# A change to a kernel

A Trainium2 kernel in raw Bass. Each change is traced through the code before it is run; then its result is given, and at the end why.

## The inputs

From the reference program:

~~~python
D_MODEL = 1024
BATCH = 1
SEQ = 256
DEPTH = 2
DEC_BATCH = 8
DEC_SEQ = 8
PAST_LEN = 2048
PAGE_SIZE = 128
SSD_HEAD_DIM = 64
SSD_WIDTH = D_MODEL
SSD_HEADS = SSD_WIDTH // SSD_HEAD_DIM
SSD_GROUPS = 2
SSD_STATE = 128
CONV_WIDTH = 4
CONV_DIM = SSD_WIDTH + 2 * SSD_GROUPS * SSD_STATE
SSD_CHUNK = 128
RET_HEADS = 4
RET_WIDTH = D_MODEL
RET_V_DIM = RET_WIDTH // RET_HEADS
RET_QK_DIM = RET_V_DIM // 2
RET_CHUNK = 128
ROPE_BASE = 10000.0
MIX_WIDTH = SSD_WIDTH + RET_WIDTH
IN_SIZES = (SSD_WIDTH, CONV_DIM, SSD_HEADS, RET_HEADS * RET_QK_DIM, RET_HEADS * RET_QK_DIM, RET_WIDTH, RET_WIDTH)
IN_DIM = SSD_WIDTH + CONV_DIM + SSD_HEADS + 2 * RET_HEADS * RET_QK_DIM + 2 * RET_WIDTH
N_MEM = 256
XA_HEADS = 4
XA_HEAD_DIM = D_MODEL // XA_HEADS
N_EGROUPS = 4
EXPERTS_PER_GROUP = 4
N_EXPERTS = N_EGROUPS * EXPERTS_PER_GROUP
TOP_K = 2
EXPERT_FF = D_MODEL // 2
RMS_EPS = 1e-6
kernel_name = 'hymba_ssd_retention_hmoe_decode_step'
~~~

The reference program's inputs, by name, type and shape:

~~~text
x_prompt: float32 [1, 256, 1024]
x_sample: float32 [8, 8, 1024]
mem_prompt: float32 [1, 256, 1024]
state_ssm: float32 [2, 8, 16, 64, 128]
state_conv: float32 [2, 8, 3, 1536]
state_ret: float32 [2, 8, 4, 128, 256]
cache_mem_k: float32 [2, 8, 256, 4, 256]
cache_mem_v: float32 [2, 8, 256, 4, 256]
norm_mix: float32 [2, 1024]
w_in: float32 [2, 1024, 5648]
conv_w: float32 [2, 4, 1536]
conv_b: float32 [2, 1536]
dt_bias: float32 [2, 16]
a_log: float32 [2, 16]
d_skip: float32 [2, 16]
ssd_gain: float32 [2, 1024]
ret_gain: float32 [2, 1024]
w_out: float32 [2, 2048, 1024]
norm_mem: float32 [2, 1024]
w_mq: float32 [2, 1024, 1024]
w_mk: float32 [2, 1024, 1024]
w_mv: float32 [2, 1024, 1024]
w_mo: float32 [2, 1024, 1024]
norm_ffn: float32 [2, 1024]
w_rg: float32 [2, 1024, 4]
b_rg: float32 [2, 4]
w_re: float32 [2, 1024, 16]
b_re: float32 [2, 16]
w_gate: float32 [2, 16, 1024, 512]
w_up: float32 [2, 16, 1024, 512]
w_down: float32 [2, 16, 512, 1024]
norm_final: float32 [1024]
~~~

## The kernel

This version passes the check below. Parts that the changes do not touch are left out, as marked.

~~~python
from contextlib import ExitStack
import numpy as np
import concourse.bass as bass
from concourse import mybir
F32 = mybir.dt.float32
ACT = mybir.ActivationFunctionType
ALU = mybir.AluOpType
AX = mybir.AxisListType
P = 128
DEPTH = 2
D = 1024
KD = D // P
SEQ = 256
DB, DS = 8, 8
NS = DB * DS
T = SEQ + NS
PAST = 2048
H, HD, G, N = 16, 64, 2, 128
CW = 4
CC = 12
RH, DK, DV = 4, 128, 256
M = 256
XH = 4
EG, EPG = 4, 4
E = 16
FC = 4
EPS = 1e-6
ROPE_BASE = 10000.0
BANK = 512
TOK0 = [0, 128, 256]
TOKN = [128, 128, 64]
SLAB = KD * P
QUAD = 4 * SLAB
RING = 4
Q_V, Q_K, Q_Q, Q_XBC, Q_DT, Q_Z, Q_G = 0, 2, 3, 4, 7, 8, 10
Q_STATE = 12
Q_OUT = 16
Q_MK, Q_MV, Q_MQ = 20, 22, 24
Q_KC, Q_VC = 26, 30
Q_MO = 34
Q_MOE = 36
QUADS = Q_MOE + 3 * E
REVS = QUADS // RING
assert QUADS % RING == 0 and Q_MOE % RING == 0
XW = CW - 1 + SEQ + DB * (CW - 1 + DS)
XS0 = CW - 1 + SEQ
XOUT = XW - (CW - 1)
def layout_of(sizes):
    at, n = {}, 0
    for name, size in sizes:
        at[name] = n
        n += size
    return at, n
CONSTS = [("ident", P), ("ones", P), ("rot", P), ("cos", T), ("sin", T), ("causal", P), ("causal_s", NS),
          ("decay", RH * P), ("decay_s", RH * NS), ("qdecay", RH * P), ("qdecay_s", RH * NS),
          ("kend", RH), ("kend_s", RH), ("own", DB), ("restart", T), ("rank", EPG), ("eps", 1)]
CAT, CN = layout_of(CONSTS)
PARAMS = [("norm_mix", KD), ("norm_mem", KD), ("norm_ffn", KD), ("norm_final", KD), ("ssd_gain", KD),
          ("ret_gain", KD), ("d_skip", KD), ("conv_b", CC), ("conv_w", CC * CW), ("dt_bias", 1), ("a_log", 1),
          ("route_b", EG + E), ("route_w", KD * (EG + E))]
PAT, PN = layout_of(PARAMS)
def gammas():
    return 1.0 - 2.0 ** (-5.0 - np.arange(RH))
def constants():
    c = np.zeros((P, CN), np.float64)
    def put(name, a):
        c[:a.shape[0], CAT[name]:CAT[name] + a.shape[1]] = a
    put("ident", np.eye(P))
    put("ones", np.ones((P, P)))
    half = DK // 2
# ... lines 71 to 75 left out
    pos = np.concatenate([np.arange(SEQ), np.tile(PAST + np.arange(DS), DB)]).astype(np.float32)
    inv = (np.float32(ROPE_BASE) ** (-np.arange(half, dtype=np.float32) / np.float32(half))).astype(np.float32)
    ang = (pos[None, :] * inv[:, None]).astype(np.float32).astype(np.float64)
    put("cos", np.tile(np.cos(ang), (2, 1)))
    put("sin", np.tile(np.sin(ang), (2, 1)))
# ... lines 81 to 89 left out
    put("qdecay", np.tile(np.concatenate([np.exp((np.arange(P) + 1) * g) for g in lg])[None], (P, 1)))
    put("qdecay_s", np.tile(np.concatenate([np.exp((np.arange(NS) % DS + 1) * g) for g in lg])[None], (P, 1)))
# ... lines 92 to 96 left out
    put("restart", np.tile(start[None], (H, 1)))
    put("rank", np.tile(np.arange(EPG, 0, -1.0)[None], (P, 1)))
    put("eps", np.full((P, 1), EPS))
    return c.astype(np.float32)
def build(nc, stream, params, consts, x_in, mem_in, y_out, st_out, conv_out, mk_out, mv_out):
    with ExitStack() as ctx:
        def sb(name, *shape):
            return ctx.enter_context(nc.sbuf_tensor(name, [P, *shape], F32))
        def sem(name):
            return ctx.enter_context(nc.semaphore(name))
        ring = sb("ring", RING, QUAD)
# ... lines 108 to 112 left out
        work = sb("work", work_n)
# ... lines 114 to 126 left out
        psum = ctx.enter_context(nc.psum_tensor("psum", [P, 8, BANK], F32))
        def view(tensor, at, *shape):
            n = int(np.prod(shape))
            v = tensor[:, at:at + n]
            if len(shape) == 1:
                return v
            names = "abcd"[:len(shape)]
            return v.rearrange(f"p ({' '.join(names)}) -> p {' '.join(names)}",
                               **{k: s for k, s in zip(names, shape)})
# ... lines 136 to 165 left out
        gates_all = view(work, 0, E, T)
        silu_gate = view(work, 5120, 2, T)
        hidden = view(work, 5760, FC, T)
        gate_row = view(work, 7040, T)
        one_row = view(work, 7360, 2, T)
        logits = view(work, 8000, 3, EG + E)
        R0 = 8100
        gmax = view(work, R0, 3)
        gsel = view(work, R0 + 10, 3, EG)
# ... lines 175 to 178 left out
        e1 = view(work, R0 + 140, 3, EPG)
        e2 = view(work, R0 + 160, 3, EPG)
# ... lines 181 to 185 left out
        gates_tok = view(work, R0 + 240, 3, EG, EPG)
        def k_(name, n, rows_=P, at=0):
            return cst[0:rows_, CAT[name] + at:CAT[name] + at + n]
        ident, ones = k_("ident", P), k_("ones", P)
        s_const = sem("s_const")
        loaded = [sem(f"s_loaded{s}") for s in range(RING)]
        freed = [sem(f"s_freed{s}") for s in range(RING)]
# ... lines 193 to 229 left out
        s_store = [sem(f"s_store{i}") for i in range(2)]
# ... lines 231 to 242 left out
        s_mkstore = sem("s_mkstore")
        s_mvstore = sem("s_mvstore")
# ... lines 245 to 256 left out
        s_rv = sem("s_rv")
        s_ra = sem("s_ra")
        s_gt = sem("s_gt")
        s_grow = sem("s_grow")
        s_orow = sem("s_orow")
        s_gb = sem("s_gb")
        s_gbout = sem("s_gbout")
        s_gate = sem("s_gate")
        s_up = sem("s_up")
        s_sg = sem("s_sg")
        s_hid = sem("s_hid")
        s_down = sem("s_down")
        s_added = sem("s_added")
        s_tstore = sem("s_tstore")
        s_ystore = sem("s_ystore")
        block = ctx.enter_context(nc.Block())
        NNORM = 3
        gam = gammas()
        def quad(eng, L, q):
            eng.wait_ge(loaded[q % RING], 16 * (L * REVS + q // RING + 1))
            return ring[:, q % RING, :]
        def tok(t):
            return slice(TOK0[t], TOK0[t] + TOKN[t])
        def heads_of(t):
            hb = BANK // TOKN[t]
            return hb, H // hb
        @block.sync
        def _(sp):
            sp.dma_start(x[:], x_in).then_inc(s_const, 16)
            sp.dma_start(cst[:], consts).then_inc(s_const, 16)
            sp.dma_start(par[:], params.rearrange("l p n -> p l n")).then_inc(s_const, 16)
            for n in range(DEPTH * REVS):
                for s in range(RING):
                    if n >= 1:
                        sp.wait_ge(freed[s], n)
                    sp.dma_start(ring[:, s, :], stream[n * RING + s]).then_inc(loaded[s], 16)
        @block.tensor
        def _(pe):
            def sums(L, k):
                pe.wait_ge(s_sq, L * NNORM + k + 1)
                for j in range(KD):
                    mm = pe.matmul(psum[:, 7, 0:T], ones, h[:, j, :], start=(j == 0), stop=(j == KD - 1))
                mm.then_inc(s_sum, 1)
            def transposes(outs_ins):
                for o, i in outs_ins:
                    mm = pe.transpose(o, i, ident[0:i.shape[0], 0:i.shape[0]])
                return mm
# ... lines 304 to 339 left out
                def turn(group, n):
                    nonlocal nt
                    if nt >= 2:
                        pe.wait_ge(s_tout, L * 19 + nt - 1)
                    b = 6 + nt % 2
                    transposes([(psum[0:n, b, i * P:(i + 1) * P], src) for i, src in enumerate(group)])\
                        .then_inc(s_t, 1)
                    nt += 1
# ... lines 348 to 489 left out
            def attention(L):
# ... lines 491 to 576 left out
                for c in range(KD):
# ... lines 578 to 585 left out
                    if c % 4 == 3:
                        pe.drain().then_inc(freed[(Q_MO + c // 4) % RING], 1)
            def moe(L):
                sums(L, 2)
# ... lines 590 to 596 left out
                pe.wait_ge(s_rv, 2 * (L + 1))
                for t in range(3):
                    mm = pe.transpose(psum[0:E, 5, TOK0[t]:TOK0[t] + TOKN[t]],
                                      gates_tok[0:TOKN[t], t, :, :], ident[0:TOKN[t], 0:TOKN[t]])
                mm.then_inc(s_gt, 1)
                for e in range(E):
                    pe.wait_ge(s_orow, L * E + e + 1)
                    if e >= 2:
                        pe.wait_ge(s_gbout, L * E + e - 1)
                    pe.matmul(psum[:, 6 + e % 2, 0:T], ones[0:E, :], one_row[0:E, e % 2, :],
                              start=True, stop=True).then_inc(s_gb, 1)
                pe.wait_ge(s_gbout, (L + 1) * E)
                with pe.Fori(0, E // 4) as i4:
                    for u in range(4):
                        seen = L * E * 4 + i4 * 16 + u * 4
                        rev = L * REVS + Q_MOE // RING + i4 * 3
                        for q in range(2):
                            s, dr = (3 * u + q) % RING, (3 * u + q) // RING
                            pe.wait_ge(loaded[s], 16 * (rev + dr + 1))
                            w = ring[:, s, :]
                            for f in range(2 * q, 2 * q + 2):
                                if f >= 2:
                                    pe.wait_ge(s_sg, seen + f - 1)
                                for j in range(KD):
                                    a = (2 * (f % 2)) * SLAB + j * P
                                    mm = pe.matmul(psum[:, f % 2, 0:T], w[:, a:a + P], h[:, j, :],
                                                   start=(j == 0), stop=(j == KD - 1))
                                mm.then_inc(s_gate, 1)
                                if f >= 2:
                                    pe.wait_ge(s_hid, seen + f - 1)
                                for j in range(KD):
                                    a = (2 * (f % 2) + 1) * SLAB + j * P
                                    mm = pe.matmul(psum[:, 2 + f % 2, 0:T], w[:, a:a + P], h[:, j, :],
                                                   start=(j == 0), stop=(j == KD - 1))
                                mm.then_inc(s_up, 1)
                            pe.drain().then_inc(freed[s], 1)
                        s, dr = (3 * u + 2) % RING, (3 * u + 2) // RING
                        pe.wait_ge(loaded[s], 16 * (rev + dr + 1))
                        w = ring[:, s, :]
                        for f in range(FC):
                            pe.wait_ge(s_hid, seen + f + 1)
                            for j in range(4):
                                a = (j * FC + f) * P
                                mm = pe.matmul(psum[:, 4 + j, 0:T], w[:, a:a + P], hidden[:, f, :],
                                               start=(f == 0), stop=(f == FC - 1), skip_group_check=True)
                                if f == FC - 1:
                                    mm.then_inc(s_down, 1)
                        for j in range(4, KD):
                            pe.wait_ge(s_added, (seen * 2) + j - 3)
                            for f in range(FC):
                                a = (j * FC + f) * P
                                mm = pe.matmul(psum[:, j, 0:T], w[:, a:a + P], hidden[:, f, :],
                                               start=(f == 0), stop=(f == FC - 1))
                            mm.then_inc(s_down, 1)
                        pe.drain().then_inc(freed[s], 1)
            pe.wait_ge(s_const, 48)
            for L in range(DEPTH):
# ... lines 654 to 658 left out
        def _(act):
            def square(L, k):
                if L or k:
                    if k == 0:
                        act.wait_ge(s_added, L * E * KD)
                    else:
                        act.wait_ge(s_xadd, L * 16 + 8 * k)
                act.activation(h[:], x[:], ACT.Square).then_inc(s_sq, 1)
                act.wait_ge(s_sum, L * NNORM + k + 1)
                act.activation(rstd[:], psum[:, 7, 0:T], ACT.Ln, scale=1.0 / D, bias=k_("eps", 1))
                act.drain()
                act.activation(rstd[:], rstd[:], ACT.Exp, scale=-0.5).then_inc(s_rstd, 1)
# ... lines 671 to 674 left out
                def evac(dst, func=ACT.Copy, rows_=P):
                    nonlocal n_evac
                    act.wait_ge(s_proj, L * 45 + n_evac + 1)
                    act.activation(dst, psum[0:rows_, n_evac % 4, 0:T], func).then_inc(s_evac, 1)
                    n_evac += 1
                def turned(dst, n, width):
                    nonlocal nt
                    act.wait_ge(s_t, L * 19 + nt + 1)
                    act.activation(dst, psum[0:n, 6 + nt % 2, 0:width], ACT.Copy).then_inc(s_tout, 1)
                    nt += 1
# ... lines 685 to 783 left out
            def attention(L):
# ... lines 785 to 820 left out
                for j in range(KD):
                    act.wait_ge(s_xo, L * 9 + j + 1)
                    act.activation(h[:, j, 0:SEQ], psum[:, j % 4, 0:SEQ], ACT.Copy).then_inc(s_xoout, 1)
                act.wait_ge(s_xo, (L + 1) * 9)
                act.activation(h[:, :, SEQ:T], psum[:, 4, :].rearrange("p (c t) -> p c t", c=KD), ACT.Copy)\
                    .then_inc(s_xoout, 1)
            def moe(L):
                square(L, 2)
                act.wait_ge(s_rv, 2 * L + 1)
                act.activation(gtmp, gtmp, ACT.Exp)
                act.activation(mt, mt, ACT.Exp)
                act.drain().then_inc(s_ra, 1)
                act.wait_ge(s_gt, L + 1)
                act.activation(gate_row[0:E, :], psum[0:E, 5, 0:T], ACT.Copy).then_inc(s_grow, 1)
                for e in range(E):
                    act.wait_ge(s_gb, L * E + e + 1)
                    act.activation(gates_all[:, e, :], psum[:, 6 + e % 2, 0:T], ACT.Copy).then_inc(s_gbout, 1)
                with act.Fori(0, E // 4) as i4:
                    for u in range(4):
                        seen = L * E * 4 + i4 * 16 + u * 4
                        for f in range(FC):
                            act.wait_ge(s_gate, seen + f + 1)
                            if f >= 2:
                                act.wait_ge(s_hid, seen + f - 1)
                            act.activation(silu_gate[:, f % 2, :], psum[:, f % 2, 0:T], ACT.Silu).then_inc(s_sg, 1)
# ... lines 846 to 852 left out
        def _(dve):
            def normed(L, k, gain, dst=h):
                dve.wait_ge(s_rstd, L * NNORM + k + 1)
                for j in range(KD):
                    a = PAT[gain] + j
                    ins = dve.scalar_tensor_tensor(out=dst[:, j, :], in0=x[:, j, :], scalar=par[:, min(L, 1), a:a + 1],
                                                   in1=rstd[:], op0=ALU.mult, op1=ALU.mult)
                ins.then_inc(s_h, 1)
# ... lines 861 to 902 left out
                dve.tensor_tensor_scan(acum_row[0:H, :], k_("restart", T, H), d[1], 0.0, ALU.mult, ALU.add)\
# ... lines 904 to 1012 left out
                    dve.tensor_tensor(kt, kt, k_("kend" + sfx, RH, n).unsqueeze(2).broadcast_to([n, RH, DK]), ALU.mult)
# ... lines 1014 to 1094 left out
            def first_of(mask, vals, top, tmp):
                dve.tensor_tensor(mask, vals, top.unsqueeze(2).broadcast_to([P, 3, EPG]), ALU.is_equal)
                dve.drain()
                dve.tensor_tensor(mask, mask, k_("rank", EPG).unsqueeze(1).broadcast_to([P, 3, EPG]), ALU.mult)
                dve.drain()
                dve.tensor_reduce(tmp, mask, AX.X, ALU.max)
                dve.drain()
                dve.tensor_tensor(mask, mask, tmp.unsqueeze(2).broadcast_to([P, 3, EPG]), ALU.is_equal)
                dve.drain()
            def moe(L):
                normed(L, 2, "norm_ffn")
# ... lines 1106 to 1118 left out
                dve.tensor_tensor(gtmp, gl, gmax.unsqueeze(2).broadcast_to([P, 3, EG]), ALU.subtract)
# ... lines 1120 to 1128 left out
                dve.drain()
                dve.tensor_reduce(m1, el, AX.X, ALU.max)
# ... lines 1131 to 1137 left out
                dve.tensor_tensor(mt, m2, m1, ALU.subtract)
                dve.drain().then_inc(s_rv, 1)
                dve.wait_ge(s_ra, L + 1)
                dve.tensor_reduce(gden, gtmp, AX.X, ALU.add)
# ... lines 1142 to 1154 left out
                for t in range(3):
                    dve.tensor_tensor(gates_tok[:, t], gsel[:, t, :].unsqueeze(2).broadcast_to([P, EG, EPG]),
                                      e1[:, t, :].unsqueeze(1).broadcast_to([P, EG, EPG]), ALU.mult)
                dve.drain().then_inc(s_rv, 1)
                for i in range(2):
                    dve.wait_ge(s_store[i], 16 * (5 - i) * (L + 1))
                dve.wait_ge(s_tstore, 16 * (L + 1))
                dve.wait_ge(s_mkstore, 16 * (L + 1))
                dve.wait_ge(s_mvstore, 16 * (L + 1))
                dve.wait_ge(s_grow, L + 1)
                for e in range(E):
                    if e >= 2:
                        dve.wait_ge(s_gb, L * E + e - 1)
                    dve.tensor_scalar(one_row[0:E, e % 2, :], gate_row[0:E, :], ident[0:E, e:e + 1], None, ALU.mult)\
                        .then_inc(s_orow, 1)
                with dve.Fori(0, E // 4) as i4:
                    for u in range(4):
                        seen = L * E * 4 + i4 * 16 + u * 4
                        for f in range(FC):
                            dve.wait_ge(s_up, seen + f + 1)
                            dve.wait_ge(s_sg, seen + f + 1)
                            sg = silu_gate[:, f % 2, :]
                            dve.tensor_tensor(sg, sg, psum[:, 2 + f % 2, 0:T], ALU.mult)
                            dve.drain()
                            dve.tensor_tensor(hidden[:, f, :], sg, gates_all[:, i4 * 4 + u, :], ALU.mult)\
                                .then_inc(s_hid, 1)
                        for j in range(KD):
                            dve.wait_ge(s_down, seen * 2 + j + 1)
                            dve.tensor_tensor(x[:, j, :], x[:, j, :], psum[:, 4 + j % 4, 0:T], ALU.add)\
                                .then_inc(s_added, 1)
# ... lines 1185 to 1191 left out
        def _(pool):
            for L in range(DEPTH):
                pool.wait_ge(s_raw_free, L + 1)
                pool.dma_start(conv_out[L], conv_tail[:]).then_inc(s_tstore, 16)
                pool.wait_ge(s_csout, L * 2 + 2)
                pool.wait_ge(s_kvout, L * 2 + 2)
                pool.dma_start(st_out[L, 0], states_out[:, 0, :]).then_inc(s_store[0], 16)
                for b in range(DB):
                    pool.wait_ge(s_newst, L * DB + b + 1)
                    pool.dma_start(st_out[L, 1 + b], states_out[:, (b + 1) % 2, :]).then_inc(s_store[(b + 1) % 2], 16)
                pool.wait_ge(s_mix, L + 1)
                pool.dma_start(mem[:], mem_in).then_inc(s_mem, 16)
                pool.wait_ge(s_mkvout, L * 16 + 8)
                pool.dma_start(mk_out[L], k_mem[:]).then_inc(s_mkstore, 16)
                pool.wait_ge(s_mkvout, L * 16 + 16)
                pool.dma_start(mv_out[L], vt_mem[:]).then_inc(s_mvstore, 16)
            pool.wait_ge(s_h, DEPTH * NNORM + 1)
            pool.dma_start(y_out, h[:]).then_inc(s_ystore, 16)
            pool.wait_ge(s_ystore, 16)
            for i in range(2):
                pool.wait_ge(s_store[i], 16 * (5 - i) * DEPTH)
            pool.wait_ge(s_mkstore, 16 * DEPTH)
            pool.wait_ge(s_mvstore, 16 * DEPTH)
            pool.wait_ge(s_tstore, 16 * DEPTH)
def kernel(x_prompt, x_sample, mem_prompt, state_ssm, state_conv, state_ret, cache_mem_k, cache_mem_v,
# ... lines 1217 to 1222 left out
    def features(a):
        a = f(a)
        return np.moveaxis(a.reshape(*a.shape[:-2], a.shape[-2] // P, P, a.shape[-1]), -3, -2)
    def slabs(w):
        k, c = w.shape
        return w.reshape(k // P, P, c // P, P).transpose(2, 1, 0, 3)
    def quads(w):
        w = w.reshape(w.shape[0], P, -1)
        per = QUAD // w.shape[2]
        return w.reshape(-1, per, P, w.shape[2]).transpose(0, 2, 1, 3).reshape(-1, P, QUAD)
    w_in, w_out = f(w_in), f(w_out)
    w_gate, w_up, w_down = f(w_gate), f(w_up), f(w_down)
# ... lines 1235 to 1237 left out
    stream = np.zeros((DEPTH, QUADS, P, QUAD), np.float32)
    for l in range(DEPTH):
        z, xbc, dt, q, k, v, g = [w_in[l][:, offs[i]:offs[i + 1]] for i in range(7)]
        st = stream[l]
# ... lines 1242 to 1255 left out
        for e in range(E):
# ... lines 1257 to 1259 left out
            st[Q_MOE + 3 * e + 2] = slabs(w_down[l, e]).transpose(1, 0, 2, 3).reshape(P, QUAD)
    params = np.zeros((DEPTH, P, PN), np.float32)
    def put(name, l, a):
        params[l, :a.shape[0], PAT[name]:PAT[name] + a.shape[1]] = a
    for l in range(DEPTH):
# ... lines 1265 to 1273 left out
        put("route_b", l, np.tile(np.concatenate([f(b_rg)[l], f(b_re)[l]])[None], (P, 1)))
# ... lines 1275 to 1287 left out
    aps = [nc.dram_tensor(n, a.shape, F32, kind="ExternalInput").ap() for n, a in ins.items()]
    aps += [nc.dram_tensor(n, s, F32, kind="ExternalOutput").ap() for n, s in outs.items()]
# ... lines 1290 to 1292 left out
    st = np.asarray(r["st_out"])
# ... lines 1294 to 1297 left out
    def memory(a):
        return np.asarray(a).transpose(0, 3, 2, 1).reshape(DEPTH, 1, M, XH, DV)
# ... lines 1300 to 1303 left out
~~~

## The check

Each version is built for the chip and then run in the instruction-level simulator with its race detector on. The run must end, and the outputs must be finite and agree with the reference within bounds. A version can fail by a data race, a semaphore race, a deadlock, NaN or inf, wrong values, a read of memory that it has not written, or a refusal by the build. The simulator fills memory that was never written with NaN and refuses most reads of bytes that still belong to an earlier tile. The race detector takes semaphore waits and drains, with what follows from them, as order. Queue order serves between TensorE's matmuls and transposes, except in the row-tile case below; on another engine it does not order a compute instruction's write after an earlier compute instruction's read, whatever the distance. It also counts as data races, when nothing orders them, two engines on one PSUM bank and 32-partition quadrant, reads included; two matmuls from different row tiles of one tiling mode into one bank and quadrant; and two Pool instructions in which different Q7 cores both read or both write the same 16 partitions, the cores being counted from each operand's start partition. A wait on an engine's compute instruction covers its earlier compute instructions. Most reads of SBUF or PSUM bytes last written under another tensor's name are refused, padding included.

## Change 1, to the kernel above

~~~diff
--- before.py
+++ after.py
@@ -25,6 +25,7 @@
 E = 16
 FC = 4
 EPS = 1e-6
+CAP = P
 ROPE_BASE = 10000.0
 BANK = 512
 TOK0 = [0, 128, 256]
@@ -53,7 +54,7 @@
     return at, n
 CONSTS = [("ident", P), ("ones", P), ("rot", P), ("cos", T), ("sin", T), ("causal", P), ("causal_s", NS),
           ("decay", RH * P), ("decay_s", RH * NS), ("qdecay", RH * P), ("qdecay_s", RH * NS),
-          ("kend", RH), ("kend_s", RH), ("own", DB), ("restart", T), ("rank", EPG), ("eps", 1)]
+          ("kend", RH), ("kend_s", RH), ("own", DB), ("restart", T), ("rank", EPG), ("eps", 1), ("slots", P)]
 CAT, CN = layout_of(CONSTS)
 PARAMS = [("norm_mix", KD), ("norm_mem", KD), ("norm_ffn", KD), ("norm_final", KD), ("ssd_gain", KD),
           ("ret_gain", KD), ("d_skip", KD), ("conv_b", CC), ("conv_w", CC * CW), ("dt_bias", 1), ("a_log", 1),
@@ -97,6 +98,7 @@
     put("restart", np.tile(start[None], (H, 1)))
     put("rank", np.tile(np.arange(EPG, 0, -1.0)[None], (P, 1)))
     put("eps", np.full((P, 1), EPS))
+    put("slots", np.tile(np.arange(1, CAP + 1.0)[None], (P, 1)))
     return c.astype(np.float32)
 def build(nc, stream, params, consts, x_in, mem_in, y_out, st_out, conv_out, mk_out, mv_out):
     with ExitStack() as ctx:
@@ -124,6 +126,7 @@
         decay_end = sb("decay_end", H)
         keep = sb("keep", H)
         conv_tail = sb("conv_tail", CC, (CW - 1) * (1 + DB))
+        spilt = ctx.enter_context(nc.sbuf_tensor("spilt", [P, DEPTH], mybir.dt.int32))
         psum = ctx.enter_context(nc.psum_tensor("psum", [P, 8, BANK], F32))
         def view(tensor, at, *shape):
             n = int(np.prod(shape))
@@ -163,13 +166,25 @@
         prob_t = view(work, 17408, XH, 2, T)
         xmax = view(work, 19968, 3, XH)
         xsum = view(work, 19980, 3, XH)
-        gates_all = view(work, 0, E, T)
-        silu_gate = view(work, 5120, 2, T)
-        hidden = view(work, 5760, FC, T)
+        chosen = view(work, 0, 3, EG, CAP)
+        chosen_t = view(work, 1536, EG, T)
+        h_tok = view(work, 2816, 3, D)
+        h_packed = view(work, 5888, KD, EG, CAP)
+        gates = view(work, 9984, EPG, EG, CAP)
+        h_group = view(work, 12032, KD, CAP)
+        y_group = view(work, 13056, D)
+        chosen_group = view(work, 14080, T)
+        silu_gate = view(work, 14400, 2, 2 * CAP)
+        hidden = view(work, 14912, FC, CAP)
+        gate_cols = view(work, 15424, 3, EPG, P)
+        all_gates = view(work, 0, E, T)
+        all_silu = view(work, 5120, 2, T)
+        all_hidden = view(work, 5760, FC, T)
         gate_row = view(work, 7040, T)
         one_row = view(work, 7360, 2, T)
-        logits = view(work, 8000, 3, EG + E)
-        R0 = 8100
+        all_w = view(work, 8192, 3, QUAD)
+        R0 = 20500
+        logits = view(work, R0 + 300, 3, EG + E)
         gmax = view(work, R0, 3)
         gsel = view(work, R0 + 10, 3, EG)
         gtmp = view(work, R0 + 30, 3, EG)
@@ -183,7 +198,11 @@
         mt = view(work, R0 + 200, 3)
         w1 = view(work, R0 + 210, 3)
         w2 = view(work, R0 + 220, 3)
-        gates_tok = view(work, R0 + 240, 3, EG, EPG)
+        slot = view(work, R0 + 230, 3)
+        over = view(work, R0 + 240, 3)
+        most = view(work, R0 + 250, 1)
+        ranked = view(work, R0 + 260, 3, EG)
+        spilt_gates = view(work, R0 + 400, 3, EG, EPG)
         def k_(name, n, rows_=P, at=0):
             return cst[0:rows_, CAT[name] + at:CAT[name] + at + n]
         ident, ones = k_("ident", P), k_("ones", P)
@@ -256,17 +275,40 @@
         s_route = sem("s_route")
         s_rv = sem("s_rv")
         s_ra = sem("s_ra")
-        s_gt = sem("s_gt")
-        s_grow = sem("s_grow")
-        s_orow = sem("s_orow")
-        s_gb = sem("s_gb")
-        s_gbout = sem("s_gbout")
+        s_ht = sem("s_ht")
+        s_htout = sem("s_htout")
+        s_cnt = sem("s_cnt")
+        s_chosen = sem("s_chosen")
+        s_pack = sem("s_pack")
+        s_packout = sem("s_packout")
+        s_gs = sem("s_gs")
+        s_gsout = sem("s_gsout")
+        s_ct = sem("s_ct")
+        s_ctout = sem("s_ctout")
+        s_group = sem("s_group")
         s_gate = sem("s_gate")
         s_up = sem("s_up")
         s_sg = sem("s_sg")
         s_hid = sem("s_hid")
         s_down = sem("s_down")
+        s_yg = sem("s_yg")
+        s_spread = sem("s_spread")
         s_added = sem("s_added")
+        s_spilt = sem("s_spilt")
+        d_start = sem("d_start")
+        d_loaded = sem("d_loaded")
+        d_gt = sem("d_gt")
+        d_grow = sem("d_grow")
+        d_orow = sem("d_orow")
+        d_gb = sem("d_gb")
+        d_gbout = sem("d_gbout")
+        d_gate = sem("d_gate")
+        d_up = sem("d_up")
+        d_sg = sem("d_sg")
+        d_hid = sem("d_hid")
+        d_down = sem("d_down")
+        d_added = sem("d_added")
+        d_end = sem("d_end")
         s_tstore = sem("s_tstore")
         s_ystore = sem("s_ystore")
         block = ctx.enter_context(nc.Block())
@@ -285,11 +327,21 @@
             sp.dma_start(x[:], x_in).then_inc(s_const, 16)
             sp.dma_start(cst[:], consts).then_inc(s_const, 16)
             sp.dma_start(par[:], params.rearrange("l p n -> p l n")).then_inc(s_const, 16)
-            for n in range(DEPTH * REVS):
-                for s in range(RING):
-                    if n >= 1:
-                        sp.wait_ge(freed[s], n)
-                    sp.dma_start(ring[:, s, :], stream[n * RING + s]).then_inc(loaded[s], 16)
+            for L in range(DEPTH):
+                for r in range(REVS):
+                    n = L * REVS + r
+                    for s in range(RING):
+                        if n >= 1:
+                            sp.wait_ge(freed[s], n)
+                        sp.dma_start(ring[:, s, :], stream[n * RING + s]).then_inc(loaded[s], 16)
+                sp.wait_ge(s_spilt, L + 1)
+                with sp.If(sp.value_load(spilt[0:1, L:L + 1], min_val=0, max_val=1) > 0):
+                    for e in range(E):
+                        sp.wait_ge(d_start, L * (E + 1) + e + 1)
+                        q = L * QUADS + Q_MOE + 3 * e
+                        sp.dma_start(all_w[:], stream[q:q + 3].rearrange("q p n -> p q n")).then_inc(d_loaded, 16)
+                with sp.Else():
+                    sp.sem_inc(d_loaded, 16 * E)
         @block.tensor
         def _(pe):
             def sums(L, k):
@@ -594,61 +646,134 @@
                         mm = pe.matmul(psum[0:TOKN[t], 6, t * 32:t * 32 + EG + E], h[:, j, tok(t)],
                                        par[:, L, a:a + EG + E], start=(j == 0), stop=(j == KD - 1))
                 mm.then_inc(s_route, 1)
-                pe.wait_ge(s_rv, 2 * (L + 1))
-                for t in range(3):
-                    mm = pe.transpose(psum[0:E, 5, TOK0[t]:TOK0[t] + TOKN[t]],
-                                      gates_tok[0:TOKN[t], t, :, :], ident[0:TOKN[t], 0:TOKN[t]])
-                mm.then_inc(s_gt, 1)
-                for e in range(E):
-                    pe.wait_ge(s_orow, L * E + e + 1)
+                for i in range(6):
+                    t, half = i // 2, i % 2
+                    if i >= 2:
+                        pe.wait_ge(s_htout, L * 6 + i - 1)
+                    transposes([(psum[0:TOKN[t], i % 2, c * P:(c + 1) * P], h[:, 4 * half + c, tok(t)])
+                                for c in range(4)]).then_inc(s_ht, 1)
+                pe.wait_ge(s_rv, 2 * L + 1)
+                for t in range(3):
+                    n = TOKN[t]
+                    o = psum[0:n, 5, t * 32:t * 32 + EG]
+                    for tt in range(t):
+                        pe.matmul(o, ones[:, 0:n], gsel[:, tt, :], start=(tt == 0), stop=False)
+                    pe.matmul(o, k_("causal", n, n), gsel[0:n, t, :], start=(t == 0), stop=True)
+                for t in range(3):
+                    n = TOKN[t]
+                    mm = pe.matmul(psum[:, 5, 96:96 + EG], ones[0:n, :], gsel[0:n, t, :], start=(t == 0), stop=(t == 2))
+                mm.then_inc(s_cnt, 1)
+                pe.wait_ge(s_htout, (L + 1) * 6)
+                pe.wait_ge(s_chosen, L * 2 + 1)
+                for j in range(KD):
+                    if j >= 4:
+                        pe.wait_ge(s_packout, L * KD + j - 3)
+                    for t in range(3):
+                        n = TOKN[t]
+                        mm = pe.matmul(psum[:, j % 4, :], h_tok[0:n, t, j * P:(j + 1) * P], chosen[0:n, t, :, :],
+                                       start=(t == 0), stop=(t == 2))
+                    mm.then_inc(s_pack, 1)
+                for g in range(EG):
+                    if g >= 2:
+                        pe.wait_ge(s_ctout, L * EG + g - 1)
+                    for t in range(3):
+                        n = TOKN[t]
+                        mm = pe.transpose(psum[:, 6 + g % 2, TOK0[t]:TOK0[t] + n], chosen[0:n, t, g, :],
+                                          ident[0:n, 0:n])
+                    mm.then_inc(s_ct, 1)
+                pe.wait_ge(s_chosen, L * 2 + 2)
+                for e in range(EPG):
                     if e >= 2:
-                        pe.wait_ge(s_gbout, L * E + e - 1)
-                    pe.matmul(psum[:, 6 + e % 2, 0:T], ones[0:E, :], one_row[0:E, e % 2, :],
-                              start=True, stop=True).then_inc(s_gb, 1)
-                pe.wait_ge(s_gbout, (L + 1) * E)
-                with pe.Fori(0, E // 4) as i4:
-                    for u in range(4):
-                        seen = L * E * 4 + i4 * 16 + u * 4
-                        rev = L * REVS + Q_MOE // RING + i4 * 3
+                        pe.wait_ge(s_gsout, L * EPG + e - 1)
+                    for t in range(3):
+                        n = TOKN[t]
+                        mm = pe.matmul(psum[:, 4 + e % 2, :], gate_cols[0:n, t, e, :], chosen[0:n, t, :, :],
+                                       start=(t == 0), stop=(t == 2))
+                    mm.then_inc(s_gs, 1)
+                pe.wait_ge(s_packout, (L + 1) * KD)
+                pe.wait_ge(s_gsout, (L + 1) * EPG)
+                pe.wait_ge(s_ctout, (L + 1) * EG)
+                with pe.Fori(0, EG) as g:
+                    pe.wait_ge(s_group, L * EG + g + 1)
+                    for u in range(EPG):
+                        seen = (L * E + g * EPG + u) * 2
+                        rev = L * REVS + Q_MOE // RING + g * 3
                         for q in range(2):
                             s, dr = (3 * u + q) % RING, (3 * u + q) // RING
                             pe.wait_ge(loaded[s], 16 * (rev + dr + 1))
                             w = ring[:, s, :]
-                            for f in range(2 * q, 2 * q + 2):
-                                if f >= 2:
-                                    pe.wait_ge(s_sg, seen + f - 1)
-                                for j in range(KD):
-                                    a = (2 * (f % 2)) * SLAB + j * P
-                                    mm = pe.matmul(psum[:, f % 2, 0:T], w[:, a:a + P], h[:, j, :],
-                                                   start=(j == 0), stop=(j == KD - 1))
-                                mm.then_inc(s_gate, 1)
-                                if f >= 2:
-                                    pe.wait_ge(s_hid, seen + f - 1)
-                                for j in range(KD):
-                                    a = (2 * (f % 2) + 1) * SLAB + j * P
-                                    mm = pe.matmul(psum[:, 2 + f % 2, 0:T], w[:, a:a + P], h[:, j, :],
-                                                   start=(j == 0), stop=(j == KD - 1))
-                                mm.then_inc(s_up, 1)
+                            for up in range(2):
+                                for i in range(2):
+                                    for j in range(KD):
+                                        a = (2 * i + up) * SLAB + j * P
+                                        mm = pe.matmul(psum[:, 2 * up + q, i * CAP:(i + 1) * CAP], w[:, a:a + P],
+                                                       h_group[:, j, :], start=(j == 0), stop=(j == KD - 1))
+                                mm.then_inc(s_up if up else s_gate, 1)
                             pe.drain().then_inc(freed[s], 1)
                         s, dr = (3 * u + 2) % RING, (3 * u + 2) // RING
                         pe.wait_ge(loaded[s], 16 * (rev + dr + 1))
                         w = ring[:, s, :]
                         for f in range(FC):
-                            pe.wait_ge(s_hid, seen + f + 1)
-                            for j in range(4):
-                                a = (j * FC + f) * P
-                                mm = pe.matmul(psum[:, 4 + j, 0:T], w[:, a:a + P], hidden[:, f, :],
-                                               start=(f == 0), stop=(f == FC - 1), skip_group_check=True)
-                                if f == FC - 1:
-                                    mm.then_inc(s_down, 1)
-                        for j in range(4, KD):
-                            pe.wait_ge(s_added, (seen * 2) + j - 3)
-                            for f in range(FC):
-                                a = (j * FC + f) * P
-                                mm = pe.matmul(psum[:, j, 0:T], w[:, a:a + P], hidden[:, f, :],
-                                               start=(f == 0), stop=(f == FC - 1))
+                            if f % 2 == 0:
+                                pe.wait_ge(s_hid, seen + f // 2 + 1)
+                            for half in range(2):
+                                a = f * D + half * BANK
+                                mm = pe.matmul(psum[:, 4 + half, :], hidden[:, f, :], w[:, a:a + BANK],
+                                               start=(u == 0 and f == 0), stop=(u == EPG - 1 and f == FC - 1))
+                        if u == EPG - 1:
                             mm.then_inc(s_down, 1)
                         pe.drain().then_inc(freed[s], 1)
+                    pe.wait_ge(s_yg, L * EG + g + 1)
+                    for j in range(KD):
+                        if j >= 2:
+                            pe.wait_ge(s_added, (L * EG + g) * KD + j - 1)
+                        pe.matmul(psum[:, 6 + j % 2, 0:T], y_group[:, j * P:(j + 1) * P], chosen_group,
+                                  start=True, stop=True).then_inc(s_spread, 1)
+                pe.wait_ge(s_spilt, L + 1)
+                with pe.If(pe.value_load(spilt[0:1, L:L + 1], min_val=0, max_val=1) > 0):
+                    dense(L)
+                with pe.Else():
+                    for sm, n in ((d_gt, 1), (d_gb, E), (d_gate, E * FC), (d_up, E * FC), (d_down, E * KD)):
+                        pe.sem_inc(sm, n)
+            def dense(L):
+                pe.wait_ge(d_start, L * (E + 1) + 1)
+                for t in range(3):
+                    mm = pe.transpose(psum[0:E, 5, TOK0[t]:TOK0[t] + TOKN[t]],
+                                      spilt_gates[0:TOKN[t], t, :, :], ident[0:TOKN[t], 0:TOKN[t]])
+                mm.then_inc(d_gt, 1)
+                for e in range(E):
+                    pe.wait_ge(d_orow, L * E + e + 1)
+                    if e >= 2:
+                        pe.wait_ge(d_gbout, L * E + e - 1)
+                    pe.matmul(psum[:, 6 + e % 2, 0:T], ones[0:E, :], one_row[0:E, e % 2, :],
+                              start=True, stop=True).then_inc(d_gb, 1)
+                pe.wait_ge(d_gbout, (L + 1) * E)
+                with pe.Fori(0, E) as e:
+                    seen = (L * E + e) * FC
+                    pe.wait_ge(d_loaded, (L * E + e + 1) * 16)
+                    for f in range(FC):
+                        if f >= 2:
+                            pe.wait_ge(d_sg, seen + f - 1)
+                        for j in range(KD):
+                            a = (2 * (f % 2)) * SLAB + j * P
+                            mm = pe.matmul(psum[:, f % 2, 0:T], all_w[:, f // 2, a:a + P], h[:, j, :],
+                                           start=(j == 0), stop=(j == KD - 1))
+                        mm.then_inc(d_gate, 1)
+                        if f >= 2:
+                            pe.wait_ge(d_hid, seen + f - 1)
+                        for j in range(KD):
+                            a = (2 * (f % 2) + 1) * SLAB + j * P
+                            mm = pe.matmul(psum[:, 2 + f % 2, 0:T], all_w[:, f // 2, a:a + P], h[:, j, :],
+                                           start=(j == 0), stop=(j == KD - 1))
+                        mm.then_inc(d_up, 1)
+                    pe.wait_ge(d_hid, seen + FC)
+                    for j in range(KD):
+                        if j >= 4:
+                            pe.wait_ge(d_added, seen * 2 + j - 3)
+                        for f in range(FC):
+                            mm = pe.matmul(psum[:, 4 + j % 4, 0:T], all_w[:, 2, f * D + j * P:f * D + (j + 1) * P],
+                                           all_hidden[:, f, :], start=(f == 0), stop=(f == FC - 1))
+                        mm.then_inc(d_down, 1)
             pe.wait_ge(s_const, 48)
             for L in range(DEPTH):
                 mixer(L)
@@ -660,7 +785,7 @@
             def square(L, k):
                 if L or k:
                     if k == 0:
-                        act.wait_ge(s_added, L * E * KD)
+                        act.wait_ge(d_end, L)
                     else:
                         act.wait_ge(s_xadd, L * 16 + 8 * k)
                 act.activation(h[:], x[:], ACT.Square).then_inc(s_sq, 1)
@@ -826,23 +951,48 @@
                     .then_inc(s_xoout, 1)
             def moe(L):
                 square(L, 2)
-                act.wait_ge(s_rv, 2 * L + 1)
+                for i in range(6):
+                    t, half = i // 2, i % 2
+                    act.wait_ge(s_ht, L * 6 + i + 1)
+                    act.activation(h_tok[0:TOKN[t], t, half * BANK:(half + 1) * BANK],
+                                   psum[0:TOKN[t], i % 2, :], ACT.Copy).then_inc(s_htout, 1)
+                act.wait_ge(s_rv, 2 * L + 2)
                 act.activation(gtmp, gtmp, ACT.Exp)
                 act.activation(mt, mt, ACT.Exp)
                 act.drain().then_inc(s_ra, 1)
-                act.wait_ge(s_gt, L + 1)
-                act.activation(gate_row[0:E, :], psum[0:E, 5, 0:T], ACT.Copy).then_inc(s_grow, 1)
-                for e in range(E):
-                    act.wait_ge(s_gb, L * E + e + 1)
-                    act.activation(gates_all[:, e, :], psum[:, 6 + e % 2, 0:T], ACT.Copy).then_inc(s_gbout, 1)
-                with act.Fori(0, E // 4) as i4:
-                    for u in range(4):
-                        seen = L * E * 4 + i4 * 16 + u * 4
+                for j in range(KD):
+                    act.wait_ge(s_pack, L * KD + j + 1)
+                    act.activation(h_packed[:, j, :, :], psum[:, j % 4, :].rearrange("p (g c) -> p g c", g=EG),
+                                   ACT.Copy).then_inc(s_packout, 1)
+                for e in range(EPG):
+                    act.wait_ge(s_gs, L * EPG + e + 1)
+                    act.activation(gates[:, e, :, :], psum[:, 4 + e % 2, :].rearrange("p (g c) -> p g c", g=EG),
+                                   ACT.Copy).then_inc(s_gsout, 1)
+                with act.Fori(0, EG) as g:
+                    for u in range(EPG):
+                        seen = (L * E + g * EPG + u) * 2
+                        for q in range(2):
+                            act.wait_ge(s_gate, seen + q + 1)
+                            act.activation(silu_gate[:, q, :], psum[:, q, 0:2 * CAP], ACT.Silu).then_inc(s_sg, 1)
+                    act.wait_ge(s_down, L * EG + g + 1)
+                    act.activation(y_group.rearrange("p (a b) -> p a b", a=2), psum[:, 4:6, :], ACT.Copy)\
+                        .then_inc(s_yg, 1)
+                act.wait_ge(s_spilt, L + 1)
+                with act.If(act.value_load(spilt[0:1, L:L + 1], min_val=0, max_val=1) > 0):
+                    act.wait_ge(d_gt, L + 1)
+                    act.activation(gate_row[0:E, :], psum[0:E, 5, 0:T], ACT.Copy).then_inc(d_grow, 1)
+                    for e in range(E):
+                        act.wait_ge(d_gb, L * E + e + 1)
+                        act.activation(all_gates[:, e, :], psum[:, 6 + e % 2, 0:T], ACT.Copy).then_inc(d_gbout, 1)
+                    with act.Fori(0, E) as e:
                         for f in range(FC):
-                            act.wait_ge(s_gate, seen + f + 1)
+                            act.wait_ge(d_gate, (L * E + e) * FC + f + 1)
                             if f >= 2:
-                                act.wait_ge(s_hid, seen + f - 1)
-                            act.activation(silu_gate[:, f % 2, :], psum[:, f % 2, 0:T], ACT.Silu).then_inc(s_sg, 1)
+                                act.wait_ge(d_hid, (L * E + e) * FC + f - 1)
+                            act.activation(all_silu[:, f % 2, :], psum[:, f % 2, 0:T], ACT.Silu).then_inc(d_sg, 1)
+                with act.Else():
+                    for sm, n in ((d_grow, 1), (d_gbout, E), (d_sg, E * FC)):
+                        act.sem_inc(sm, n)
             act.wait_ge(s_const, 48)
             for L in range(DEPTH):
                 mixer(L)
@@ -1102,6 +1252,11 @@
                 dve.tensor_tensor(mask, mask, tmp.unsqueeze(2).broadcast_to([P, 3, EPG]), ALU.is_equal)
                 dve.drain()
             def moe(L):
+                for i in range(2):
+                    dve.wait_ge(s_store[i], 16 * (5 - i) * (L + 1))
+                dve.wait_ge(s_tstore, 16 * (L + 1))
+                dve.wait_ge(s_mkstore, 16 * (L + 1))
+                dve.wait_ge(s_mvstore, 16 * (L + 1))
                 normed(L, 2, "norm_ffn")
                 dve.memset(logits[:], 0.0)
                 dve.drain()
@@ -1116,6 +1271,7 @@
                 dve.tensor_reduce(gmax, gl, AX.X, ALU.max)
                 dve.drain()
                 first_of(gsel, gl, gmax, mt)
+                dve.drain().then_inc(s_rv, 1)
                 dve.tensor_tensor(gtmp, gl, gmax.unsqueeze(2).broadcast_to([P, 3, EG]), ALU.subtract)
                 for t in range(3):
                     dve.tensor_tensor(epick[:, t], logits[:, t, EG:].rearrange("p (g e) -> p g e", g=EG),
@@ -1126,7 +1282,23 @@
                 dve.tensor_tensor(el, el, epick[:, :, 2, :], ALU.add)
                 dve.drain()
                 dve.tensor_tensor(el, el, epick[:, :, 3, :], ALU.add)
-                dve.drain()
+                dve.wait_ge(s_cnt, L + 1)
+                dve.memset(ranked, 0.0)
+                dve.drain()
+                for t in range(3):
+                    n = TOKN[t]
+                    dve.tensor_tensor(ranked[0:n, t, :], gsel[0:n, t, :], psum[0:n, 5, t * 32:t * 32 + EG], ALU.mult)
+                dve.tensor_reduce(most, psum[:, 5, 96:96 + EG], AX.X, ALU.max)
+                dve.drain()
+                dve.tensor_reduce(slot, ranked, AX.X, ALU.max)
+                dve.tensor_scalar(spilt[:, L:L + 1], most, float(CAP), None, ALU.is_gt)
+                dve.drain().then_inc(s_spilt, 1)
+                for t in range(3):
+                    n = TOKN[t]
+                    for g in range(EG):
+                        dve.tensor_scalar(chosen[0:n, t, g, :], k_("slots", CAP, n), slot[0:n, t:t + 1],
+                                          gsel[0:n, t, g:g + 1], ALU.is_equal, ALU.mult)
+                dve.drain().then_inc(s_chosen, 1)
                 dve.tensor_reduce(m1, el, AX.X, ALU.max)
                 dve.drain()
                 first_of(e1, el, m1, mt)
@@ -1153,35 +1325,68 @@
                 dve.tensor_tensor(e1, e1, e2, ALU.add)
                 dve.drain()
                 for t in range(3):
-                    dve.tensor_tensor(gates_tok[:, t], gsel[:, t, :].unsqueeze(2).broadcast_to([P, EG, EPG]),
-                                      e1[:, t, :].unsqueeze(1).broadcast_to([P, EG, EPG]), ALU.mult)
-                dve.drain().then_inc(s_rv, 1)
-                for i in range(2):
-                    dve.wait_ge(s_store[i], 16 * (5 - i) * (L + 1))
-                dve.wait_ge(s_tstore, 16 * (L + 1))
-                dve.wait_ge(s_mkstore, 16 * (L + 1))
-                dve.wait_ge(s_mvstore, 16 * (L + 1))
-                dve.wait_ge(s_grow, L + 1)
-                for e in range(E):
-                    if e >= 2:
-                        dve.wait_ge(s_gb, L * E + e - 1)
-                    dve.tensor_scalar(one_row[0:E, e % 2, :], gate_row[0:E, :], ident[0:E, e:e + 1], None, ALU.mult)\
-                        .then_inc(s_orow, 1)
-                with dve.Fori(0, E // 4) as i4:
-                    for u in range(4):
-                        seen = L * E * 4 + i4 * 16 + u * 4
+                    for e in range(EPG):
+                        dve.tensor_scalar(gate_cols[:, t, e, :], ones, e1[:, t, e:e + 1], None, ALU.mult)
+                dve.drain().then_inc(s_chosen, 1)
+                dve.tensor_scalar(over, slot, float(CAP), None, ALU.is_gt)
+                dve.drain()
+                dve.tensor_tensor(e2, e1, over.unsqueeze(2).broadcast_to([P, 3, EPG]), ALU.mult)
+                dve.drain()
+                for t in range(3):
+                    dve.tensor_tensor(spilt_gates[:, t], gsel[:, t, :].unsqueeze(2).broadcast_to([P, EG, EPG]),
+                                      e2[:, t, :].unsqueeze(1).broadcast_to([P, EG, EPG]), ALU.mult)
+                for g in range(EG):
+                    dve.wait_ge(s_ct, L * EG + g + 1)
+                    dve.tensor_copy(chosen_t[:, g, :], psum[:, 6 + g % 2, 0:T]).then_inc(s_ctout, 1)
+                dve.wait_ge(s_packout, (L + 1) * KD)
+                dve.wait_ge(s_gsout, (L + 1) * EPG)
+                dve.drain()
+                with dve.Fori(0, EG) as g:
+                    dve.tensor_copy(h_group, h_packed[:, :, g, :])
+                    dve.tensor_copy(chosen_group, chosen_t[:, g, :])
+                    dve.drain().then_inc(s_group, 1)
+                    for u in range(EPG):
+                        seen = (L * E + g * EPG + u) * 2
+                        for q in range(2):
+                            dve.wait_ge(s_up, seen + q + 1)
+                            dve.wait_ge(s_sg, seen + q + 1)
+                            sg = silu_gate[:, q, :]
+                            dve.tensor_tensor(sg, sg, psum[:, 2 + q, 0:2 * CAP], ALU.mult)
+                            dve.drain()
+                            dve.tensor_tensor(hidden[:, 2 * q:2 * q + 2, :], sg.rearrange("p (f c) -> p f c", f=2),
+                                              gates[:, u, g, :].unsqueeze(1).broadcast_to([P, 2, CAP]), ALU.mult)\
+                                .then_inc(s_hid, 1)
+                    for j in range(KD):
+                        dve.wait_ge(s_spread, (L * EG + g) * KD + j + 1)
+                        dve.tensor_tensor(x[:, j, :], x[:, j, :], psum[:, 6 + j % 2, 0:T], ALU.add)\
+                            .then_inc(s_added, 1)
+                with dve.If(dve.value_load(spilt[0:1, L:L + 1], min_val=0, max_val=1) > 0):
+                    dve.drain().then_inc(d_start, 1)
+                    dve.wait_ge(d_grow, L + 1)
+                    for e in range(E):
+                        if e >= 2:
+                            dve.wait_ge(d_gb, L * E + e - 1)
+                        dve.tensor_scalar(one_row[0:E, e % 2, :], gate_row[0:E, :], ident[0:E, e:e + 1], None,
+                                          ALU.mult).then_inc(d_orow, 1)
+                    with dve.Fori(0, E) as e:
+                        seen = (L * E + e) * FC
                         for f in range(FC):
-                            dve.wait_ge(s_up, seen + f + 1)
-                            dve.wait_ge(s_sg, seen + f + 1)
-                            sg = silu_gate[:, f % 2, :]
+                            dve.wait_ge(d_up, seen + f + 1)
+                            dve.wait_ge(d_sg, seen + f + 1)
+                            sg = all_silu[:, f % 2, :]
                             dve.tensor_tensor(sg, sg, psum[:, 2 + f % 2, 0:T], ALU.mult)
                             dve.drain()
-                            dve.tensor_tensor(hidden[:, f, :], sg, gates_all[:, i4 * 4 + u, :], ALU.mult)\
-                                .then_inc(s_hid, 1)
+                            dve.tensor_tensor(all_hidden[:, f, :], sg, all_gates[:, e, :], ALU.mult)\
+                                .then_inc(d_hid, 1)
                         for j in range(KD):
-                            dve.wait_ge(s_down, seen * 2 + j + 1)
+                            dve.wait_ge(d_down, seen * 2 + j + 1)
                             dve.tensor_tensor(x[:, j, :], x[:, j, :], psum[:, 4 + j % 4, 0:T], ALU.add)\
-                                .then_inc(s_added, 1)
+                                .then_inc(d_added, 1)
+                        dve.drain().then_inc(d_start, 1)
+                with dve.Else():
+                    for sm, n in ((d_start, E + 1), (d_orow, E), (d_hid, E * FC), (d_added, E * KD)):
+                        dve.sem_inc(sm, n)
+                dve.drain().then_inc(d_end, 1)
             dve.wait_ge(s_const, 48)
             for L in range(DEPTH):
                 mixer(L)
@@ -1257,7 +1462,7 @@
             gs, us = slabs(w_gate[l, e]), slabs(w_up[l, e])
             gu = np.stack([gs, us], 1).reshape(2 * FC, P, SLAB)
             st[Q_MOE + 3 * e:Q_MOE + 3 * e + 2] = quads(gu)
-            st[Q_MOE + 3 * e + 2] = slabs(w_down[l, e]).transpose(1, 0, 2, 3).reshape(P, QUAD)
+            st[Q_MOE + 3 * e + 2] = w_down[l, e].reshape(FC, P, D).transpose(1, 0, 2).reshape(P, QUAD)
     params = np.zeros((DEPTH, P, PN), np.float32)
     def put(name, l, a):
         params[l, :a.shape[0], PAT[name]:PAT[name] + a.shape[1]] = a
~~~

### Trace

1. Diff in order.
 - `CAP = P`; a constant `slots` of 128 columns, holding 1..128.
 - `spilt`, int32 [128, 2].
 - New views in `work`: `chosen`, `chosen_t`, `h_tok`, `h_packed`, `gates`, group buffers, `gate_cols`; a fallback set `all_*`; `R0` moves to 20500.
 - Semaphores: `s_gt`..`s_gbout` go; `s_ht`..`s_spilt` and the `d_*` set arrive.
 - SP: the same ring loads split by layer, then an If that loads `all_w`.
 - PE: h transposes, counts, packing, chosen transposes, gate spreading, group loop, `dense`.
 - ACT: matching evacuations; `square` waits on `d_end`.
 - DVE: store waits move to the head of `moe`; slots, `chosen`, group loop, fallback.
 - Host: `w_down` becomes [P, FC*D].

2. Do live views overlap? `chosen` 0..1536, `chosen_t` ..2816, `h_tok` ..5888, `h_packed` ..9984, `gates` ..12032, `h_group` ..13056, `y_group` ..14080, `chosen_group` ..14400, `silu_gate` ..14912, `hidden` ..15424, `gate_cols` ..16960. Disjoint. Fallback: gates ..5120, silu ..5760, hidden ..7040, `gate_row` ..7360, `one_row` ..8000, `all_w` 8192..20480; the router area begins at 20500 and `spilt_gates` ends at 20948. `work_n` is left out, so whether 20948 fits is not visible. New router views: `slot` 230..233, `over` 240..243, `most` 250, `ranked` 260..272, `logits` 300..360, `spilt_gates` 400..448. Disjoint; some neighbours are left out.

3. Does SP still load correctly? n = L*21 + r, slots 0..3, wait `freed[s]` >= n: the same sequence. It reaches `wait_ge(s_spilt, L + 1)` after issuing the layer's last quads; `s_spilt` comes before the expert loop and needs no later load. Layer 1 loads wait behind the If, but in the fallback PE and DVE need only `all_w` at that point. No cycle.

4. Early PE. The transposes write banks 0 and 1 with i >= 2 waiting `s_htout` i-1: i=2 waits 1, i=5 waits 4. Earlier readers of those banks were DVE's adds into `x`, which `square` waits for through `s_xadd`, so `s_sq` covers them. ACT reads rows 0:TOKN[t] only, so `h_tok` rows 64..127 of t=2 stay unwritten; packing uses `h_tok[0:n, ...]`, n=64 there.

5. Counts in bank 5. After `s_rv` 2L+1 (a drain following `first_of(gsel...)`), t=0 uses causal; t=1 ones then causal; t=2 ones twice and a causal of K=64. Each group ends before the next start, and per the Trainium skill's PSUM page a starting matmul clears bits, not data, so columns 0, 32 and 64 survive the start for 96:100. The causal matrix needs 1 where partition <= column; its construction is left out. `logits` is memset, so padded rows of `gsel` are finite, and tile 2 is used only as lhs/rhs rows 0:64.

6. Is anything read on DVE before it lands? `memset(ranked)`, drain, three multiplies and `most`, drain, then `slot` and `spilt`, drain with `s_spilt`. `chosen` compares slots 1..128 with `slot` and multiplies by `gsel`; drain, `s_chosen`. A token of rank 129 gets no slot. `gate_cols` reads `e1` after its drain. `el`'s last add is followed by the `ranked` drain before `m1` reads it.

7. The `s_rv` tally: one in the new drain, one in the old drain after `mt`; the old third place is removed. Two per layer; ACT waits 2L+2 for exp, PE 2L+1. Can these block each other? ACT's exp needs DVE past `s_cnt`; `s_cnt` needs only `s_rv` 2L+1 and `s_htout`, which ACT gave before. PE at packing j=4 waits `s_packout` 1, given after ACT's exps. DVE waits `s_ra`, then proceeds to the `s_ct` copies. Each chain ends.

8. Bank reuse before the loop. Packing banks j%4: j=4 waits 1, j=7 waits 4, right. Bank 6 held router logits read by DVE; `s_chosen` 2L+1 covers it. Bank 5 at e=1 of the gate spread is after `s_chosen` 2L+2, so DVE's count reads are done. `s_ct` g=2 waits `s_ctout` 1; `s_gs` e=2 waits `s_gsout` 1.

9. Group loop, L=0 g=0: DVE copies, drain, `s_group` 1. u=0: seen 0, slots 0 and 1, revision 9; gate banks 0/1, up banks 2/3. u=1: seen 2, slots 3 and 0 (dr 1), then slot 1. Middle g=2,u=2: seen 20. Last g=3,u=3, L=1: seen 62, waits up to 64, equal to 2*32 increments. Can PE overwrite bank 0 at u+1 while ACT still reads it? PE waited `s_hid` seen+2 before finishing down; DVE had waited both `s_sg` and `s_up`. That closes banks 0..3 and `silu_gate`. `hidden` is rewritten only after `s_up` of u+1, which covers the down matmuls.

10. Down: banks 4 and 5 accumulate from u=0,f=0 to u=3,f=3, one increment per g. Interleaved groups lie in different banks, so no bits are cleared across them. The old interleaving carried `skip_group_check=True`, this one does not; what the check demands is not visible, though neither group is read or restarted while open. The next start at g+1 follows `s_yg`. ACT writes `y_group` after `s_down` of g+1, which covers PE's spread reads. Weight layout: `f * D + half * BANK` matches the new host transpose.

11. Spread: [slot, feature] transposed against `chosen_group` [slot, T] gives [feature, T]. j=2 waits 8(4L+g)+1, right; j=0 of the next g follows `s_group`, whose drain covers the adds. Empty slots have zero h and zero gate, so they contribute finite zero. Rewriting `h_group` and `chosen_group` follows `s_spread`.

12. Fallback taken: `d_start` 17L+1 after a drain; SP loads, PE transposes `spilt_gates`. `d_start` reaches 17 per layer. Reload e+1 waits 17L+e+2, after DVE has seen all 8 `d_down`. PE at e+1 writing bank 4 unguarded is behind `d_loaded`, itself behind that drain. `all_hidden`: f=2 waits as before. `one_row` e=2 waits `d_gb` 1. Stream index L*84+36+3e is the expert's quads.

13. Fallback not taken: PE adds 1,16,64,64,128; ACT 1,16,64; DVE 17,16,64,128; SP 256. These equal the taken branch's totals: `d_loaded` 16*16, `d_added` 16*8. Waits on them exist only in taken branches, and each semaphore's increments come from one engine or its queued DMAs. Any width limit on `sem_inc` of 256 is something the Trainium skill does not say.

14. SP, PE and ACT read the same `spilt[0:1, L]` after `s_spilt`; DVE reads its own after drains. Column 1 is written later without touching column 0. The next layer's `square` waits `d_end`, a drain after the last x add, and PE's reads of h precede it through `s_spread` or `d_down`.

15. Store waits at the head of `moe`: Pool's stores need `s_newst`, `s_mkvout` and earlier, all produced before `moe`, so they clear.

16. Weighing. No race, count mismatch or cycle appears in the printed lines. Residual doubts are the unseen `work_n`, the causal orientation and builder checks. The riskiest new access is the `all_w` load over the group buffers, closed by `dve.drain().then_inc(d_start, 1)` after the last `s_spread` wait. The forecast is a pass.

Verdict before the run: it passes the check (chance of passing: 79 in 100).

### Result

The version passed the check.

## Why change 1 passed

A near version deadlocked:

~~~text
DeadlockException: Deadlock detected!
simulate(): machine quiescent with 43 timeline(s) still parked — deadlock:
  core 0 I-347: parked on SemWait { wait: SyncWait { sync_type: semaphore, id: 105, ant_name: Some("s_freed0"), wait_mode: sem_ge_imm, wait_value: Some(31), wait_reg: None }, receive_overhead_ns: 0 }
  core 0 I-4929: parked on SemWait { wait: SyncWait { sync_type: semaphore, id: 174, ant_name: Some("s_rv"), wait_mode: sem_ge_imm, wait_value: Some(4), wait_reg: None }, receive_overhead_ns: 29 }
[cut]
~~~

From that version to this one:

~~~diff
--- before.py
+++ after.py
@@ -653,5 +653,5 @@
                     transposes([(psum[0:TOKN[t], i % 2, c * P:(c + 1) * P], h[:, 4 * half + c, tok(t)])
                                 for c in range(4)]).then_inc(s_ht, 1)
-                pe.wait_ge(s_rv, 3 * L + 1)
+                pe.wait_ge(s_rv, 2 * L + 1)
                 for t in range(3):
                     n = TOKN[t]
@@ -957,5 +957,5 @@
                     act.activation(h_tok[0:TOKN[t], t, half * BANK:(half + 1) * BANK],
                                    psum[0:TOKN[t], i % 2, :], ACT.Copy).then_inc(s_htout, 1)
-                act.wait_ge(s_rv, 3 * L + 2)
+                act.wait_ge(s_rv, 2 * L + 2)
                 act.activation(gtmp, gtmp, ACT.Exp)
                 act.activation(mt, mt, ACT.Exp)
~~~

The delicate place is the `s_rv` tally. The change adds `dve.drain().then_inc(s_rv, 1)` after `first_of(gsel, gl, gmax, mt)`, keeps the one after `mt`, and drops the one after `gates_tok`. So DVE gives two per layer, four in all. The waits `pe.wait_ge(s_rv, 2 * L + 1)` and `act.wait_ge(s_rv, 2 * L + 2)` ask for 1 and 2, then 3 and 4.

The near version used `3 * L + 1` and `3 * L + 2`. Layer 0 is unchanged, but layer 1 asks PE for 4 and ACT for 5. The message shows a wait for `s_rv` at 4, which is likely PE's. DVE has then given only 3: its fourth increment stands behind `dve.wait_ge(s_cnt, L + 1)`, and PE increments `s_cnt` only after the parked wait. That is a cycle. ACT's 5 exceeds the total anyway. `s_freed0` at 31 fits SP: in layer 1 the experts start at revolution 21 + 9 = 30, and the load for 31 needs the first expert quad freed.

The deciding rule comes from the code: a wait must not exceed the increments given before it, without needing the waiter's own later signals. The message agrees. The slot, bank and fallback counts recompute as well; whether the fallback branch was taken is not shown.

On a chip. No chip run of this version is shown, and a pass in the simulator leaves that open.

The trace in hindsight. The forecast was right. Step 7 decided it: two `s_rv` increments per layer, waits 2L+1 and 2L+2, and `s_cnt` needing only the first. One detail of step 7 is false: "the old third place is removed". The old kernel incremented `s_rv` in two places per layer, and the second was removed. The remaining counts recompute. Step 2 left `work_n` open, step 5 the causal matrix and step 10 the group check; the result settles these for the simulated run. Step 4 rested partly on left-out attention lines. The `sem_inc` of 256 in step 13 passed the build, while its execution depends on the branch taken, which is not shown.

To carry over. When a change adds, moves or drops increments of a semaphore used once per layer, recount the increments per layer and evaluate each wait at the second layer, since a wrong multiplier of L is invisible at L = 0. Also check that the increment needed does not stand behind a signal that the waiter gives later.
